# A change to a kernel

A Trainium2 kernel in raw Bass. Each change is traced through the code before it is run; then its result is given, and at the end why.

## The inputs

From the reference program:

~~~python
D_MODEL = 1024
BATCH = 1
SEQ = 1024
DEPTH = 1
MIX_WIDTH = D_MODEL
RWKV_WIDTH = MIX_WIDTH // 2
RWKV_HEAD_DIM = 64
RWKV_HEADS = RWKV_WIDTH // RWKV_HEAD_DIM
RWKV_DECAY_LORA = 64
RWKV_AAA_LORA = 64
RWKV_GATE_LORA = 128
RWKV_GN_EPS = 64e-5
GLA_WIDTH = MIX_WIDTH - RWKV_WIDTH
GLA_HEADS = 4
GLA_DV = GLA_WIDTH // GLA_HEADS
GLA_DK = GLA_DV // 2
GLA_KEY_WIDTH = GLA_HEADS * GLA_DK
GLA_GATE_LORA = 16
GLA_GATE_TEMP = 16.0
GLA_CHUNK = 64
CONV_WIDTH = 3
PLE_DIM = 256
D_FF = -(-8 * D_MODEL // (3 * 256)) * 256
NORM_EPS = 1e-6
RWKV_SPLITS = (RWKV_WIDTH, 2 * RWKV_WIDTH, 3 * RWKV_WIDTH,
               3 * RWKV_WIDTH + 2 * RWKV_DECAY_LORA,
               3 * RWKV_WIDTH + 2 * RWKV_DECAY_LORA + RWKV_AAA_LORA)
RWKV_IN_WIDTH = RWKV_SPLITS[-1] + RWKV_GATE_LORA
GLA_SPLITS = (2 * GLA_KEY_WIDTH + GLA_WIDTH, 2 * GLA_KEY_WIDTH + 2 * GLA_WIDTH)
GLA_IN_WIDTH = GLA_SPLITS[-1] + 2 * GLA_GATE_LORA
IN_WIDTH = RWKV_IN_WIDTH + GLA_IN_WIDTH
CHUNK = 64
def setup_inputs(seed=0):
    out = dict(first_inputs(seed))
    for name, value in second_inputs(seed + 1).items():
        if name != "x":
            out[name + "_2"] = value
    return out
def setup_inputs(seed=0):
    import zlib
    import numpy as np
    out = dict(_drawn_inputs(seed))
    spreads = {}
    factors = {'rwkv_ln_b': 5.726,
     'gla_a_up': 2.943,
     'ple_gate_b': 8.0,
     'ada_b_2': 3.321,
     'norm_gains_2': 7.216}
    for name, (base, spread) in spreads.items():
        noise = np.random.default_rng([zlib.crc32(name.encode()), seed]).standard_normal(out[name].shape)
        drawn = base * np.exp(spread * noise) if base else spread * noise
        out[name] = __import__('jax').numpy.asarray(drawn.astype(out[name].dtype))
    for name, factor in factors.items():
        out[name] = (out[name] * factor).astype(out[name].dtype)
    return out
~~~

## The kernel

This version passes the check below. Parts that the changes do not touch are left out, as marked.

~~~python
from contextlib import ExitStack
import numpy as np
import concourse.bass as bass
from concourse import mybir
P = 128
T = 1024
D = 1024
KD = D // P
HALF = 512
FF = 2816
NF = FF // P
HEAD_PAIRS = 4
BLK = 128
NBLK = T // BLK
CH = 64
# ... lines 16 to 84 left out
    def sem(self, name):
        self.sems.append(self.nc.alloc_semaphore(name=name))
        return self.sems[-1]
# ... lines 88 to 91 left out
def cst(core, name, n=0):
    a = CONST[name] + n
    return core.const[:, a * P:(a + 1) * P] if a < N_STAY else core.rows[:, (a - N_STAY) * P:(a - N_STAY + 1) * P]
# ... lines 95 to 102 left out
class Marks:
    def __init__(self, sem, names):
        self.sem, self.names, self.next = sem, names, 0
    def begin(self, engine):
        engine.sem_inc(self.sem, 1)
    def before(self, turn):
        return self.sem, turn * len(self.names) + 1
# ... lines 110 to 113 left out
    def by(self, name, turn=0):
        return self.sem, turn * len(self.names) + (self.names.index(name) + 2)
# ... lines 116 to 118 left out
def vec(core, name, n=0):
# ... lines 120 to 157 left out
    def __init__(self, core, ctx, name, weights, first=0):
        self.core, self.name, self.weights, self.first, self.kt = core, name, weights, first, weights.shape[2] // P
# ... lines 160 to 173 left out
def dense(core, name, w, act_hi, act_lo, segments, act_epilogue, dve_epilogue=None, pool_epilogue=None,
# ... lines 175 to 179 left out
    with ExitStack() as ctx:
        acc = ctx.enter_context(nc.psum_tensor(f"{name}_acc", [P, 2, T], F32))
        filled, drained, other_loaded = (core.sem(f"{name}_{x}") for x in ("filled", "drained", "other_loaded"))
        block = ctx.enter_context(nc.Block())
# ... lines 184 to 231 left out
        def _(pe):
            def body(m, r, kind):
# ... lines 234 to 237 left out
                for k in range(kt):
                    for part, x in ((w_hi, act_hi), (w_hi, act_lo), (w_lo, act_hi)):
                        for h in range(2):
                            mm = pe.matmul(acc[:, slot, h * HALF:(h + 1) * HALF], part[:, slot, k],
# ... lines 242 to 248 left out
def joint(core, name, y, y_gain, h, gain, shift, hi, lo, store=None, load=None, ahead=None,
# ... lines 250 to 254 left out
    with ExitStack() as ctx:
        sq = ctx.enter_context(nc.sbuf_tensor(f"{name}_sq", [P, slots, HALF], F32))
        tmp = ctx.enter_context(nc.sbuf_tensor(f"{name}_tmp", [P, slots, HALF], F32))
        root = ctx.enter_context(nc.sbuf_tensor(f"{name}_root", [P, len(groups), n_blocks], F32))
        sums = ctx.enter_context(nc.psum_tensor(f"{name}_sums", [P, len(groups), HALF], F32))
        rs = ctx.enter_context(nc.psum_tensor(f"{name}_rs", [P, len(groups), HALF], F32))
# ... lines 261 to 267 left out
        block = ctx.enter_context(nc.Block())
# ... lines 269 to 314 left out
        def _(pe):
            count = 0
            for n in range(len(groups)):
                for m in range(KD):
                    pe.wait_ge(sq_ready, count + 1)
                    for b in range(n_blocks):
                        mm = pe.matmul(sums[:, n, b * P:(b + 1) * P], sq[:, count % slots, b * P:(b + 1) * P],
# ... lines 322 to 326 left out
                for b in range(n_blocks):
                    mm = pe.matmul(rs[:, n, b * P:(b + 1) * P], root[:, n, b:b + 1].to_broadcast([P, P]),
# ... lines 329 to 397 left out
class Modulation:
    def __init__(self, core, ctx, name, dram_ada, c, mod, first, per_step, n_part=6):
        sb = lambda n, shape: ctx.enter_context(core.nc.sbuf_tensor(f"{name}_{n}", shape, F32))
        self.core, self.dram_ada, self.c, self.mod, self.first = core, dram_ada, c, mod, first
        self.ada, self.part = sb("ada", [P, 2, KD, P]), sb("ada_part", [P, n_part, P])
        self.sums = ctx.enter_context(core.nc.psum_tensor(f"{name}_mod", [P, 3 * KD], F32))
        self.loaded = [core.sem(f"{name}_ada_loaded{s}") for s in range(2)]
        self.added, self.used, self.taken, self.scaled = (core.sem(f"{name}_ada_{s}") for s in ("added", "used", "taken", "scaled"))
# ... lines 406 to 437 left out
def gla_project(core, w, xn_hi, xn_lo, z, away, dram_ada, c, mod, dram_const, dram_a_up):
    nc = core.nc
    two = range(2)
    n_tiles = NZG
    with ExitStack() as ctx:
        def sb(name, shape):
            return ctx.enter_context(nc.sbuf_tensor(f"gp_{name}", shape, F32))
# ... lines 445 to 449 left out
        acc = ctx.enter_context(nc.psum_tensor("gp_acc", [P, 2, T], F32))
        side = ctx.enter_context(nc.psum_tensor("gp_side", [P, 3, HALF], F32))
        lora, sums = z[:, 12], z[:, 12:16]
        sem = lambda name: core.sem(f"gp_{name}")
# ... lines 454 to 459 left out
        block = ctx.enter_context(nc.Block())
# ... lines 461 to 619 left out
def gla_mix(core, dram_const, z, y, w):
# ... lines 621 to 624 left out
    two, heads = range(2), range(4)
    with ExitStack() as ctx:
        def sb(name, shape):
            return ctx.enter_context(nc.sbuf_tensor(f"gm_{name}", shape, F32))
# ... lines 629 to 649 left out
        loaded, zeroed, y_taken = core.sem("gm_loaded"), core.sem("gm_zeroed"), core.sem("gm_y_taken")
# ... lines 651 to 664 left out
        block = ctx.enter_context(nc.Block())
        def at(d, j):
            return j if d == 0 else NBLK - 1 - j
        def tokens(d, j):
            return slice(at(d, j) * BLK, at(d, j) * BLK + BLK)
# ... lines 670 to 741 left out
        def _(pe):
            pe_made.begin(pe)
            pe_out.begin(pe)
            def mm(out, lhs, moving, start=True):
                return pe.matmul(out, lhs, moving, start=start, stop=True, skip_group_check=True)
# ... lines 747 to 770 left out
            def scores(j, n):
                pe.wait_ge(*dve_made.by(f"qk{n}", j))
                q, k = (lambda rows, i, own, a=a: ring[rows, slot(j, n), a, i, own] for a in two)
                if n in low_levels:
                    if j:
                        pe.wait_ge(*dve_made.by("masked", j - 1))
                    ins = low_scores(n, q, k)
                else:
                    s = LEVELS[n]
                    if n == 5 and j:
                        pe.wait_ge(*act_high.by("high", j - 1))
                    for i in two:
                        for b in range(BLK // s):
                            keys, queries = (slice(c * s, c * s + s) for c in (b, b ^ 1))
                            for par in two:
                                rows = slice(64 * par, 64 * par + 64)
                                ins = mm(high_of[keys, par, i, queries], k(rows, i, keys), q(rows, i, queries))
                ins.then_inc(*pe_made(f"score{n}"))
# ... lines 789 to 801 left out
            def from_states(j):
                pe.wait_ge(*(dve_made.by("state", j - 1) if j else (zeroed, 1)))
                if j:
                    pe.wait_ge(y_taken, j)
# ... lines 806 to 846 left out
        def _(dve):
# ... lines 848 to 851 left out
            def level_diff(j, n):
# ... lines 853 to 856 left out
                if j * len(LEVELS) + n >= n_ring:
                    before, level = ring_user(j, n)
                    dve.wait_ge(*pe_made.by(f"score{level}", before))
# ... lines 860 to 870 left out
            def state_factors(j, d):
                dve.wait_ge(*act_made.by(f"to_end{d}", j))
                x = qk_s[:, j % 2, d].rearrange("p a i t -> p (a i) t")
                dve.tensor_tensor(x, x, z[:, 0:4, tokens(d, j)], ALU.mult).then_inc(*dve_made(f"qk_s{d}"))
            def level_factors(j, n):
                dve.wait_ge(*act_made.by(f"exp{n}", j))
                x = ring[:, slot(j, n)].rearrange("p a i t -> p (a i) t")
                dve.tensor_tensor(x, x, z[:, 0:4, tokens(0, j)], ALU.mult).then_inc(*dve_made(f"qk{n}"))
# ... lines 879 to 901 left out
            def add_outputs(j):
                dve.wait_ge(*pe_out.by("out", j))
                dve.wait_ge(y_taken, j)
                for d in two:
                    out = y_of[:, :, :, tokens(d, j)]
                    ins = dve.tensor_tensor(out, out, ps_o[:, :, d], ALU.add)
                ins.then_inc(y_taken, 1)
            for j in range(NBLK):
# ... lines 910 to 915 left out
                for n in levels:
# ... lines 917 to 919 left out
                    if n == 3 and j > NBLK // 2:
                        add_outputs(j - 1)
                    if n == 4:
# ... lines 923 to 928 stand in the diff
    with ExitStack() as ctx:
        def sb(name, shape):
            return ctx.enter_context(nc.sbuf_tensor(f"rp_{name}", shape, F32))
        edge = sb("edge", [P, 2, T + 2])
        share = sb("share", [P, 2, NZR])
        ka_rest = sb("ka_rest", [P, HEAD_PAIRS])
# ... lines 935 to 937 left out
        rate = sb("rate", [P, T])
        modulation = Modulation(core, ctx, "rp", dram_ada, c, mod, 3 * KD, (2, 2, 2, 2, 2, 2, 2, 2, 2, 1, 2, 1, 2), 4)
        k_factor = sb("k_factor", [P, T])
        acc = ctx.enter_context(nc.psum_tensor("rp_acc", [P, 2, T], F32))
        side = ctx.enter_context(nc.psum_tensor("rp_side", [P, 3, HALF], F32))
        gla_squares, gla_scale = [z[:, m] for m in range(4)], z[:, 14]
        cum = [[z[:, n + d] for d in two] for n in (0, 2, 8, 10)]
# ... lines 945 to 951 stand in the diff
        tanh_ready, rates_copied, squared, unit_made = (sem(x) for x in ("tanh_ready", "rates_copied", "squared", "unit_made"))
        act_took, dve_took, kk_scaled, kk_rooted = sem("act_took"), sem("dve_took"), sem("kk_scaled"), sem("kk_rooted")
        cum_ready, kk_ready, b_ready, factor_ready, k_ready = (
            sem(f"{x}_ready") for x in ("cum", "kk", "b", "factor", "k"))
        cum_kept, kk_kept, b_kept = ([sem(f"{x}{i}_kept") for i in pairs] for x in ("cum", "kk", "b"))
        block = ctx.enter_context(nc.Block())
# ... lines 958 to 963 left out
        hooks = {(1, 1): both_halves("gla_sum"),
# ... lines 965 to 969 left out
                 (8, 1): both_halves("rate", 0),
                 (9, 0): spread_units("kk_spread", 0, 0), (9, 1): spread_units("kk_spread", 0, 1),
                 (10, 0): both_halves("rate", 1), (10, 1): both_halves("rate", 2),
# ... lines 973 to 978 left out
        def taken(*unit):
            n = units.index(unit) + 1
            own = unit[0] in by_act
            return act_took if own else dve_took, sum((u[0] in by_act) == own for u in units[:n])
        def bank(*unit):
# ... lines 984 to 989 left out
        def _(sp):
# ... lines 991 to 993 left out
            def keep_cum(i):
                for d in two:
                    sp.wait_ge(cum_ready, i * 2 + d + 1)
                    sp.dma_start(row(i, 3 * d), cum[i][d]).then_inc(cum_kept[i], 16)
            def keep_kk(i):
                sp.wait_ge(kk_ready, i + 1)
                sp.dma_start(row(i, 1), kk[i]).then_inc(kk_kept[i], 16)
            def keep_b(i):
                sp.wait_ge(b_ready, i + 1)
                sp.dma_start(row(i, 2), b[i]).then_inc(b_kept[i], 16)
# ... lines 1004 to 1012 left out
            for s in range(NZR):
                if s + 3 < NZR:
                    load_weights(s + 3)
                if s == 3:
                    sp.wait_ge(mixed, 2)
                    sp.dma_start(z[64:128, 13, HALF:T], z[0:64, 13, HALF:T]).then_inc(rates_copied, 16)
                if s in (3, 4, 7, 9):
                    keep_cum((3, 4, 7, 9).index(s))
                if s in (10, 12):
                    keep_kk(s - 10)
                    keep_kk(s - 9)
# ... lines 1024 to 1029 stand in the diff
                sp.wait_ge(b_kept[i], 16)
        @block.scalar
        def _(act):
            def weights_hi(s):
# ... lines 1034 to 1036 left out
                if s == 0:
                    for k in range(0, KD, 2):
                        act.copy(w.w_hi[:, 0, k:k + 2], w.raw[:, 0, k:k + 2]).then_inc(first_hi, 1)
                    act.wait_ge(first_hi, KD // 2)
                    act.sem_inc(w.hi_ready, 1)
                else:
                    act.copy(w.w_hi_of(s), w.raw[:, s % 2]).then_inc(w.hi_ready, 1)
            def drain(s):
# ... lines 1045 to 1047 left out
                act.activation(edge[:, s % 2, 1:T + 1], acc[:, s % 2], ACT.Identity, scale=share[:, 1, ORDER[s]:ORDER[s] + 1]
# ... lines 1049 to 1061 left out
            def removal_rate(i):
# ... lines 1063 to 1065 left out
                for hf in two:
                    act.wait_ge(*made("rate", i, hf))
                    act.activation(half(rate, hf), bank("rate", i, hf), ACT.Sigmoid, bias=vec(core, "a0", i)
                                   ).then_inc(act_took, 1)
                act.wait_ge(*taken("rate", i, 1))
# ... lines 1071 to 1074 left out
            def square(i):
                act.wait_ge(mixed, i + 3)
                if i in (1, 2):
                    act.wait_ge(cum_kept[0], 32)
# ... lines 1079 to 1083 left out
            for s in range(NZR):
# ... lines 1085 to 1115 left out
                if s == 8:
                    decay_rates(3, 1)
                if s == 10:
                    removal_rate(1)
# ... lines 1120 to 1125 stand in the diff
                dve.wait_ge(w.hi_ready, s + 1)
                dve.tensor_tensor(w.lo_of(s), w.raw[:, s % 2], w.w_hi_of(s).bitcast(F32), ALU.subtract).then_inc(w.lo_ready, 1)
            def mix(s):
                out = z[:, PLACE[ORDER[s]]]
# ... lines 1130 to 1132 left out
            def scale_gla(m, hf):
                dve.wait_ge(*made("gla_spread", m, hf))
                y = half(y_gla[:, m], hf)
                dve.scalar_tensor_tensor(y, y, vec(core, "gla_norm"), bank("gla_spread", m, hf), ALU.mult, ALU.mult
                                         ).then_inc(dve_took, 1)
            def gate_gla(m):
                dve.wait_ge(*taken("gla_spread", m, 1))
                dve.tensor_tensor(y_gla[:, m], y_gla[:, m], z[:, 8 + m], ALU.mult).then_inc(gla_gated, 1)
            def accumulate(i):
                for d in two:
                    dve.wait_ge(*taken("decay", i, d, 1))
                    x = cum[i][d] if d == 0 else cum[i][d][:, ::-1]
                    mask = keep[:, 0:T] if d == 0 else keep[:, T:0:-1]
                    dve.tensor_tensor_scan(x, mask, x, 0.0, ALU.mult, ALU.add).then_inc(cum_ready, 1)
            def removal_keys(i, hf):
                dve.wait_ge(*made("kk_spread", i, hf))
                if i == 1:
                    dve.wait_ge(cum_kept[2], 32)
                if i == 2:
                    dve.wait_ge(kk_kept[0], 16)
                    dve.wait_ge(b_ready, 1)
                if i == 3:
                    dve.wait_ge(cum_kept[3], 32)
                dve.scalar_tensor_tensor(half(kk[i], hf), half(z[:, 4 + i], hf), vec(core, "k_k", i), bank("kk_spread", i, hf),
                                         ALU.mult, ALU.mult).then_inc(dve_took, 1)
            def both_removal_keys(i):
                for n in (i, i + 1):
                    dve.wait_ge(*taken("kk_spread", n, 1))
                    dve.sem_inc(kk_ready, 1)
            def removal(i):
                dve.wait_ge(kk_ready, i + 1)
                dve.wait_ge(*taken("rate", i, 1))
                if i:
                    dve.wait_ge(*((cum_kept[3], 32) if i == 1 else (b_kept[i - 1], 16)))
                else:
                    dve.wait_ge(cum_kept[2], 32)
                dve.scalar_tensor_tensor(b[i], kk[i], -1.0, rate[:, :], ALU.mult, ALU.mult).then_inc(b_ready, 1)
# ... lines 1170 to 1178 left out
            for s in range(NZR):
# ... lines 1180 to 1202 left out
                if s == 3:
                    dve.wait_ge(*taken("gla_sum", 1))
# ... lines 1205 to 1210 left out
                if s == 7:
                    for hf in two:
                        dve.wait_ge(*made("norm", hf))
                        dve.tensor_scalar(half(kk_scale, hf), bank("norm", hf), 1e-24, None, ALU.max).then_inc(dve_took, 1)
                        dve.wait_ge(*taken("norm", hf))
                        dve.sem_inc(kk_scaled, 1)
# ... lines 1217 to 1224 left out
        def _(pool):
            def around(s):
# ... lines 1227 to 1230 left out
                if place in (2, 3):
                    pool.wait_ge(cum_kept[1], 32)
                if place == 8:
                    pool.wait_ge(kk_kept[1], 16)
                    pool.wait_ge(b_ready, 2)
                if place == 9:
                    pool.wait_ge(b_kept[0], 16)
                if place == 10:
                    pool.wait_ge(kk_kept[3], 16)
                    pool.wait_ge(b_ready, 4)
                if place == 11:
                    pool.wait_ge(b_kept[3], 16)
                x = edge[:, s % 2]
                pool.tensor_tensor(z[:, place], x[:, 0:T], x[:, 2:T + 2], ALU.add).then_inc(summed, 1)
# ... lines 1245 to 1257 left out
        def _(pe):
# ... lines 1259 to 1313 left out
            def first_tile():
                for k in range(KD):
                    pe.wait_ge(first_hi, k // 2 + 1)
# ... lines 1317 to 1371 left out
def rwkv_mix(core, dram_const, z, mod, gains, prepared):
    nc = core.nc
    levels = range(1, 6)
    n_groups, n_turns = 2, NBLK
    heads = two = range(2)
    chunks = [slice(0, CH), slice(CH, P)]
    with ExitStack() as ctx:
        def sb(name, shape):
            return ctx.enter_context(nc.sbuf_tensor(f"rw_{name}", shape, F32))
        masks = sb("masks", [P, 1 + 2 + 1 + 10, P])
        eye = masks[:, 0, 0:CH]
        both_scores = masks[:, 1:3]
# ... lines 1384 to 1392 stand in the diff
        beta = sb("beta", [P, 2, 2, BLK])
        queried = sb("queried", [P, 2, 2, 2, 2, BLK])
        alpha, rho = queried[:, :, :, :, 0], queried[:, :, :, :, 1]
        beta_end = sb("beta_end", [P, 2, 2, BLK])
        kappa_end = sb("kappa_end", [P, 2, 2, BLK])
        decay = sb("decay", [P, 3, 2, 2, 2])
        beta_tok = sb("beta_tok", [P, 2, 2, 2, BLK])
        kappa_tok = sb("kappa_tok", [P, 2, 2, 2, BLK])
        v_tok = sb("v_tok", [P, 2, 2, 2, BLK])
# ... lines 1402 to 1413 left out
        state_kept = sb("state_kept", [P, 2, 2, CH])
        ps = ctx.enter_context(nc.psum_tensor("rw_ps", [P, 8, 512], F32))
        F0, LX, LT, R0, Y0 = 0, 2, 3, 4, 6
# ... lines 1417 to 1423 stand in the diff
            s = 2 ** n
            first, to_next = (s, 4 * CH - s) if transposed else (0, 4 * CH + s)
            return bass.AP(tensor=a.tensor, offset=a.offset + first,
                           ap=[a.ap[0], [to_next, 2], [2 * s, 4 * CH // (2 * s)], [1, s]])
        def joined_one(a, n, half):
            return a.rearrange("p (b two s) -> p b two s", two=2, s=2 ** n)[:, :, half]
        def compact(bank, first, n):
            return ps[:, bank, first:first + 4 * CH].rearrange("p (d k s) -> p d k s", d=2, s=2 ** n)
# ... lines 1432 to 1441 stand in the diff
            return slice(h * CH, (h + 1) * CH)
        def upto(d):
            return e_rho[:, d, :, :, 1:CH + 1] if d == 0 else e_rho[:, d, :, :, 0:CH]
        def before(d):
            return e_rho[:, d, :, :, 0:CH] if d == 0 else e_rho[:, d, :, :, 1:CH + 1]
# ... lines 1447 to 1454 left out
        def token_banks(n):
            return ps[:, F0:F0 + 2, n * 4 * CH:(n + 1) * 4 * CH].rearrange("p h (a t) -> p h a t", t=CH)
        def by_step(a, m):
            return a[:, ::-1] if m else a[:, :]
        act_exp = Marks(core.sem("rw_act_exp"), ["e_rho", "e_beta", "decay"])
        act_front = Marks(core.sem("rw_act_front"), ["beta_tok", "kappa_tok", "v_tok", "nv"])
        pool_front = Marks(core.sem("rw_pool_front"), ["beta", "kappa", "alpha", "rho", "beta_end", "kappa_end",
                                                       "mp_eye", "xt0"])
        dve_front = Marks(core.sem("rw_dve_front"), ["beta0", "beta1", "kappa0", "kappa1", "x"])
        pe_front = Marks(core.sem("rw_pe_front"), ["beta0", "beta1", "kappa0", "kappa1", "beta_tok", "kappa_tok",
# ... lines 1465 to 1475 left out
        def cum_of(t, d):
            return fed[t // 2 % 2][:, t % 2, d, 4 * d:4 * d + 2]
        def kk_of(t, d):
            return fed[t // 2 % 2][:, t % 2, d, 2 - 2 * d:4 - 2 * d]
        def b_of(t, d):
            return fed[t // 2 % 2][:, t % 2, d, 4 - 2 * d:6 - 2 * d]
# ... lines 1482 to 1485 left out
        def _(sp):
            def feed(t):
                if t >= 4:
                    sp.wait_ge(*pool_front.by("rho", t - 4))
                g, j = divmod(t, n_turns)
                for d in two:
                    sp.dma_start(fed[t // 2 % 2][:, t % 2, d], prepared[:, g, 2 * d:2 * d + 6, tokens(d, j)]
# ... lines 1493 to 1500 stand in the diff
                feed(t)
        @blk.scalar
        def _(act):
# ... lines 1504 to 1510 stand in the diff
                for d in range(2):
                    ins = act.activation(upto(d), by_chunk(cum_of(t, d)), ACT.Exp, scale=-DECAY)
                ins.then_inc(*act_exp("e_rho"))
                if t:
                    act.wait_ge(*pe_front.by("kappa1", t - 1))
                    act.wait_ge(*pool_front.by("kappa_end", t - 1))
                for d in range(2):
                    ins = act.activation(e_beta[:, d], cum_of(t, d), ACT.Exp, scale=DECAY)
                ins.then_inc(*act_exp("e_beta"))
                act.wait_ge(*act_exp.by("e_rho", t))
                if t >= 3:
                    act.wait_ge(*pool_made.by("kept1", t - 3))
                act.copy(decay[:, t % 3, 0], e_rho[:, 0, :, :, CH])
                act.copy(decay[:, t % 3, 1], e_rho[:, 1, :, :, 0]).then_inc(*act_exp("decay"))
            def beta_out(t, par):
                act.wait_ge(*pe_front.by("beta_tok", t))
                act.copy(by_head(beta_tok[:, par]), token_banks(0)).then_inc(*act_front("beta_tok"))
            def kappa_out(t, par):
                act.wait_ge(*pe_front.by("kappa_tok", t))
                act.copy(by_head(kappa_tok[:, par]), token_banks(1)).then_inc(*act_front("kappa_tok"))
            def v_out(t, par):
                act.wait_ge(*pe_front.by("v_tok", t))
                act.copy(by_head(v_tok[:, par]), token_banks(0)).then_inc(*act_front("v_tok"))
            def nv_out(t, last_read):
                act.wait_ge(*pe_front.by("nv", t))
                if last_read is not None:
                    act.wait_ge(*last_read)
                act.copy(flat(nv), ps[:, F0 + 1]).then_inc(*act_front("nv"))
# ... lines 1539 to 1544 left out
            def turn(g, j, t, par, ahead):
# ... lines 1546 to 1562 left out
                if j < n_turns // 2:
                    act.wait_ge(*pe_made.by("y1", t))
                    if g and j == 0:
                        act.wait_ge(y_taken, t)
                    for d in two:
                        ins = act.copy(by_chunk(y[:, :, tokens(d, j)]).rearrange("p q c t -> p c q t"), y_psum(d))
                    ins.then_inc(y_taken, 1)
            turns(turn)
        @blk.gpsimd
        def _(pool):
# ... lines 1573 to 1575 left out
            pool.memset(e_rho[:, 1, :, :, CH:CH + 1], 1.0).then_inc(cleared, 1)
            eyes = eye.rearrange("p (a t) -> p a t", a=1)
            def factors(g, j, t):
                pool.wait_ge(*act_exp.by("e_beta", t))
                if t:
                    pool.wait_ge(*pe_front.by("kappa1", t - 1))
                    pool.wait_ge(*pool_front.by("beta_end", t - 1))
                for d in two:
                    ins = pool.tensor_tensor(beta[:, d], b_of(t, d), e_beta[:, d], ALU.mult)
                ins.then_inc(*pool_front("beta"))
                pool.wait_ge(*pool_front.by("beta", t))
                for d in two:
                    ins = pool.tensor_tensor(kappa[:, d], z[:, 4 + 2 * g:6 + 2 * g, tokens(d, j)], e_beta[:, d], ALU.mult)
                ins.then_inc(*pool_front("kappa"))
            def queries(g, j, t, par):
                pool.wait_ge(*act_exp.by("e_rho", t))
                pool.wait_ge(cleared, 1)
                if t >= 2:
                    pool.wait_ge(*pe_made.by("ya1", t - 2))
                for d in two:
                    ins = pool.tensor_tensor(by_chunk(alpha[:, par, d]), by_chunk(kk_of(t, d)), before(d), ALU.mult)
                ins.then_inc(*pool_front("alpha"))
                for d in two:
                    ins = pool.tensor_tensor(by_chunk(rho[:, par, d]), by_chunk(z[:, 2 * g:2 * g + 2, tokens(d, j)]), upto(d),
                                             ALU.mult)
                ins.then_inc(*pool_front("rho"))
            def ends(t):
                last = decay[:, t % 3].rearrange("p d q (c a) -> p (d q c) a", a=1).to_broadcast([P, 8, CH])
                pool.wait_ge(*act_exp.by("decay", t))
                if t:
                    pool.wait_ge(*pe_front.by("kappa_tok", t - 1))
                pool.wait_ge(*pool_front.by("kappa", t))
                for name, src, dst in (("beta_end", beta, beta_end), ("kappa_end", kappa, kappa_end)):
                    pool.tensor_tensor(dst[:, :].rearrange("p d q (c t) -> p (d q c) t", c=2),
                                       src[:, :].rearrange("p d q (c t) -> p (d q c) t", c=2), last, ALU.mult
                                       ).then_inc(*pool_front(name))
            def kept(t, m, state_made):
                pool.wait_ge(*state_made)
                pool.wait_ge(*act_exp.by("decay", t))
                pool.tensor_tensor(state_kept[:, :], state[:, :], decay_of(t, m), ALU.mult).then_inc(*pool_made(f"kept{m}"))
            def first_inverse(t, par):
                whole_mp = mp[:, par].rearrange("p d h q t -> p (d h q) t")
                pool.wait_ge(*dve_front.by("beta1", t))
                pool.tensor_tensor(whole_mp, whole_mp, eyes.to_broadcast([P, 8, CH]), ALU.add).then_inc(*pool_front("mp_eye"))
                pool.wait_ge(*pool_front.by("mp_eye", t))
                if t:
                    pool.wait_ge(*pe_made.by("xx1", t - 1))
                pool.tensor_tensor(xt0[:, :].rearrange("p d h q t -> p d (h q) t"),
                                   mp[:, par].rearrange("p d h q t -> p d (h q) t"),
# ... lines 1625 to 1631 stand in the diff
            factors(0, 1, 1)
            def turn(g, j, t, par, ahead):
                if ahead:
                    queries(*divmod(t + 1, n_turns), t + 1, 1 - par)
# ... lines 1636 to 1644 left out
        def _(pe):
            for made in (pe_front, pe_made):
                made.begin(pe)
            def mm(out, lhs, moving, start=True):
                return pe.matmul(out, lhs, moving, start=start, stop=True, skip_group_check=True)
            def by_chunks(n, lhs, moving):
                for d in two:
                    for q in two:
                        for h in heads:
                            for c in two:
# ... lines 1655 to 1666 stand in the diff
                return by_chunks(n, lambda h, d, q, c: tile_of_pair(d, q)[rows_of(h), chunks[c]],
                                 lambda h, d, q, c: eye[rows_of(h)])
            def front_beta(t, par, d, banks_free):
                pe.wait_ge(*pool_front.by("rho", t))
                if banks_free is not None:
                    pe.wait_ge(*banks_free)
                if d:
                    pe.wait_ge(*dve_front.by("beta0", t))
                scores(d, beta, par).then_inc(*pe_front(f"beta{d}"))
            def front_kappa(t, par, d):
                pe.wait_ge(*dve_front.by(("beta1", "kappa0")[d], t))
# ... lines 1678 to 1684 stand in the diff
                pe.wait_ge(*act_front.by("beta_tok", t))
                turned(1, lambda d, q: kappa_end[:, d, q]).then_inc(*pe_front("kappa_tok"))
            def front_v(g, j, t):
                pe.wait_ge(*act_front.by("kappa_tok", t))
                turned(0, lambda d, q: z[:, 8 + 2 * g + q, tokens(d, j)]).then_inc(*pe_front("v_tok"))
            def front_nv(t, par):
                pe.wait_ge(*act_front.by("v_tok", t))
                for m in two:
                    for h in heads:
                        for q in two:
                            for c, at in enumerate(chunks):
                                o = (m * 4 + h * 2 + q) * CH
                                ins = mm(ps[at, F0 + 1, o:o + CH], ak[at, par, c ^ m, h, q],
# ... lines 1698 to 1707 stand in the diff
            front_nv(0, 0)
            def from_state(t, par, m):
                for q in two:
                    for h in heads:
                        for c, at in enumerate(chunks):
                            ins = mm(ps[at, R0 + h, q * CH:(q + 1) * CH], alpha[rows_of(h), par, c ^ m, q, at],
                                     state[rows_of(h), c ^ m, q], start=(q == 0))
                for q in two:
                    for h in heads:
                        for c, at in enumerate(chunks):
                            ins = mm(ps[rows_of(h), R0 + c, 3 * P + q * CH:3 * P + (q + 1) * CH],
                                     kappa_tok[at, par, c ^ m, q, rows_of(h)], v_tok[at, par, c ^ m, q, rows_of(h)],
                                     start=False)
                ins.then_inc(*pe_made(f"rhs{m}"))
            def state_to_output(t, par, m):
                if m:
                    pe.wait_ge(*pe_made.by("y0", t))
                for q in two:
                    for h in heads:
                        for c, at in enumerate(chunks):
                            ins = mm(ps[rows_of(h), Y0 + c, (m * 2 + q) * CH:(m * 2 + q + 1) * CH],
                                     state[rows_of(h), c ^ m, q], rho[rows_of(h), par, c ^ m, q, at],
# ... lines 1730 to 1754 left out
            def turn(g, j, t, par, ahead):
                for n in levels:
                    if n == 1:
                        pe.wait_ge(*dve_front.by("x", t))
# ... lines 1759 to 1792 left out
                    if n == 1:
                        if t:
                            pe.wait_ge(y_taken, t)
# ... lines 1796 to 1825 left out
        def _(dve):
            for made in (dve_front, dve_made, dve_zero, dve_bonus):
# ... lines 1828 to 1830 left out
            dve.wait_ge(mod_ready, 1)
            own = core.vec[:, VEC["gains2"]:VEC["gains2"] + 4 * KD].rearrange("p (a k) -> p a k", k=KD)
            for half in range(2):
                shift, scale, gate = (mod[:, (3 * half + n) * KD:(3 * half + n + 1) * KD] for n in range(3))
# ... lines 1835 to 1840 stand in the diff
                ins = dve.tensor_copy(mx[:, n].rearrange("p d h q t -> p (d h q) t"), eyes.to_broadcast([P, 8, CH]))
            ins.then_inc(eyes_ready, 1)
# ... lines 1843 to 1851 stand in the diff
                dve.wait_ge(*pool_front.by("xt0", t))
                if t:
                    dve.wait_ge(*dve_made.by("xt4", t - 1))
                dve.transpose(flat(x), flat(xt0)).then_inc(*dve_front("x"))
# ... lines 1856 to 1865 left out
            def bonus(g, j, t):
                dve.wait_ge(*pool_front.by("rho", t))
                blocks = slice(NBLK - 1 - j, j + 1, 2 * j + 1 - NBLK)
                for q in two:
                    i = 2 * g + q
                    r, k = (z[:, m].rearrange("p (n t) -> p n t", t=BLK)[:, blocks] for m in (i, 4 + i))
# ... lines 1872 to 1879 left out
            def turn(g, j, t, par, ahead):
# ... lines 1881 to 1912 left out
                if j >= n_turns // 2:
                    dve.wait_ge(*pe_made.by("y1", t))
                    dve.wait_ge(y_taken, t)
# ... lines 1916 to 1920 left out
                    ins.then_inc(y_taken, 1)
# ... lines 1922 to 1924 left out
def rwkv_finish(core, dram_const, dram_lora, z, y_gla, ext, ext_r, ahead):
    nc = core.nc
    with ExitStack() as ctx:
# ... lines 1928 to 1930 left out
        core.rows = ext[:, 39:41].rearrange("p b t -> p (b t)")
        ps = ctx.enter_context(nc.psum_tensor("rf_ps", [P, 8, 512], F32))
# ... lines 1933 to 1939 left out
        block = ctx.enter_context(nc.Block())
# ... lines 1941 to 1961 left out
        def _(pe):
            def product(lhs, rhs, first_bank, **flags):
                for hf in range(2):
                    mm = pe.matmul(ps[0:lhs.shape[-1], first_bank + hf], lhs, rhs[:, hf * HALF:(hf + 1) * HALF], **flags)
# ... lines 1966 to 2045 left out
        self.first, self.made, self.bank, self.by_act, self.by_dve, self.before = {}, [], {}, {}, {}, {}
# ... lines 2047 to 2087 left out
        def sb(name, shape):
            return ctx.enter_context(core.nc.sbuf_tensor(f"be_{name}", shape, F32))
# ... lines 2090 to 2125 left out
class HalfJoint:
    def __init__(self, core, sems, s, ps, plan, before, y, y_ready, y_gain, h, h_loaded=None, norm=False, gain=None,
                 shift=None, x=None, x_free=None):
        self.core, self.sems, self.s, self.ps, self.plan = core, sems, s, ps, plan
# ... lines 2130 to 2190 left out
    def pe(self, pe, at):
        plan, s, sems = self.plan, self.s, self.sems
        for stage, (sum_at, spread_at) in enumerate(((plan.sum_y, plan.spread_y), (plan.sum_h, plan.spread_h))):
            if sum_at == at:
# ... lines 2195 to 2198 left out
                for b in range(HALF // P):
                    mm = pe.matmul(self.ps[:, 4, 4 * stage + b:4 * stage + b + 1], s.total[:, b * P:(b + 1) * P],
                                   cst(self.core, "ones")[:, 0:1], start=True, stop=True)
                mm.then_inc(sems.summed, 1)
            if spread_at == at:
                pe.wait_ge(sems.recip, self.n_sums + stage + 1)
                for b in range(HALF // P):
                    mm = pe.matmul(self.ps[:, 5 + stage, b * P:(b + 1) * P],
# ... lines 2207 to 2280 left out
def back_end(core, a, big, big_r, ext, ext_r, w, gains, out):
# ... lines 2282 to 2284 left out
    with ExitStack() as ctx:
        s = BackScratch(core, ctx)
        ps = ctx.enter_context(nc.psum_tensor("be_ps", [P, 8, HALF], F32))
# ... lines 2288 to 2300 left out
        block = ctx.enter_context(nc.Block())
# ... lines 2302 to 2411 left out
        def _(pe):
# ... lines 2413 to 2418 left out
            def whole(n, x, x_ready=None, joint=None, at=None):
                bank, slot = steps.bank[n, 0], n % 3
# ... lines 2421 to 2423 left out
                for k in range(KD):
# ... lines 2425 to 2428 left out
                    for i, (part, xs) in enumerate(((w.hi[:, slot], x[0]), (w.hi[:, slot], x[1]), (w.lo(slot), x[0]))):
                        mm = pe.matmul(ps[:, bank], part[:, k * P:(k + 1) * P], xs(k), start=(k == 0 and i == 0),
# ... lines 2431 to 2435 left out
            def swiglu(f, half, x_ready):
# ... lines 2437 to 2440 left out
                for j in range(NF):
# ... lines 2442 to 2444 left out
                    for m in range(KD):
                        if j == 0 or m == 0:
                            enter(n, m)
                        for i, (part, x) in enumerate(((w.hi[:, slot], hi), (w.hi[:, slot], lo), (w.lo(slot), hi))):
                            mm = pe.matmul(ps[:, m], part[:, m * P:(m + 1) * P], x, start=(j == 0 and i == 0),
# ... lines 2450 to 2452 left out
            def embedding(n, half):
                slot = n % 3
                pe.wait_ge(p_lo_made, half + 1)
                for g in range(4):
                    enter(n, g)
                    for k in range(2):
                        at = slice((2 * g + k) * P, (2 * g + k + 1) * P)
                        for i, (part, x) in enumerate(((w.hi[:, slot], p_hi), (w.hi[:, slot], p_lo), (w.lo(slot), p_hi))):
                            mm = pe.matmul(ps[:, steps.bank[n, g]], part[:, at], x[:, k, cols(half)],
# ... lines 2462 to 2700 left out
def build(nc, a, out):
    with ExitStack() as ctx:
        core = Core(nc, ctx)
        core.vec = ctx.enter_context(nc.sbuf_tensor("vec", [P, NVEC], F32))
        core.const = ctx.enter_context(nc.sbuf_tensor("const", [P, N_STAY * P], F32))
# ... lines 2706 to 2711 left out
        prepared = nc.dram_tensor("rwkv_prepared", (P, 2, 8, T), F32, kind="Internal").ap()
# ... lines 2713 to 2795 left out
~~~

## The check

Each version is built for the chip and then run in the instruction-level simulator with its race detector on. The run must end, and the outputs must be finite and agree with the reference within bounds. A version can fail by a data race, a semaphore race, a deadlock, NaN or inf, wrong values, a read of memory that it has not written, or a refusal by the build. The simulator fills memory that was never written with NaN and refuses most reads of bytes that still belong to an earlier tile.

## Change 1, to the kernel above

~~~diff
--- before.py
+++ after.py
@@ -923,6 +923,13 @@
                         next_state(j)
                 masked(j)
             add_outputs(NBLK - 1)
+def turn_tokens(d, j):
+    n = j if d == 0 else NBLK - 1 - j
+    return slice(n * BLK, (n + 1) * BLK)
+def fed_pair(pieces):
+    return pieces.rearrange("p (s d k t) -> p s d k t", s=2, d=2, k=6)
+def first_fed(z):
+    return fed_pair(z[:, 12:15].rearrange("p a t -> p (a t)"))
 def rwkv_project(core, w, xn_hi, xn_lo, z, y_gla, dram_ada, c, mod, dram_const, dram_lora, prepared):
     nc = core.nc
     two, pairs = range(2), range(HEAD_PAIRS)
@@ -945,7 +952,7 @@
         squares, kk_scale = [z[:, n] for n in (15, 0, 1, 14)], z[:, 15]
         kk, b = [z[:, n] for n in (14, 8, 14, 10)], [z[:, n] for n in (9, 11, 11, 11)]
         sem = lambda name: core.sem(f"rp_{name}")
-        first_hi = sem("first_hi")
+        first_hi, fed_early, exp_table = sem("first_hi"), sem("fed_early"), sem("exp_table")
         filled, edged, summed, mixed = (sem(x) for x in ("filled", "edged", "summed", "mixed"))
         ready, lora_loaded, keep_loaded, spread_loaded = (sem(x) for x in ("ready", "lora_loaded", "keep_loaded", "spread_loaded"))
         gla_squared, gla_scaled, gla_gated = sem("gla_squared"), sem("gla_scaled"), sem("gla_gated")
@@ -1024,6 +1031,17 @@
                     keep_b(s - 10)
                 if s in (11, 13):
                     keep_b(s - 10)
+            for i in (0, 1):
+                sp.wait_ge(cum_kept[i], 32)
+                sp.wait_ge(kk_kept[i], 16)
+                sp.wait_ge(b_kept[i], 16)
+            sp.wait_ge(kk_kept[2], 16)
+            sp.wait_ge(*taken("rate", 3, 1))
+            fed = first_fed(z)
+            for t in two:
+                for d in two:
+                    sp.dma_start(fed[:, t, d], prepared[:, 0, 2 * d:2 * d + 6, turn_tokens(d, t)]).then_inc(fed_early, 16)
+            sp.wait_ge(fed_early, 64)
             for i in pairs:
                 sp.wait_ge(cum_kept[i], 32)
                 sp.wait_ge(kk_kept[i], 16)
@@ -1120,6 +1138,7 @@
                 if s == 12:
                     removal_rate(3)
             drain(NZR - 1)
+            act.activation(ka_rest[:, 0:1], cst(core, "ones")[:, 0:1], ACT.Exp).then_inc(exp_table, 1)
         @block.vector
         def _(dve):
             def weights_lo(s):
@@ -1384,9 +1403,7 @@
         pairs_t = masks[:, 3].rearrange("p (d t) -> p d t", d=2)
         level_mask = masks[:, 4:14].rearrange("p (n a) t -> p n (a t)", a=2)
         y = sb("y", [P, 2, T])
-        def fed_pair(pieces):
-            return pieces.rearrange("p (s d k t) -> p s d k t", s=2, d=2, k=6)
-        fed = (fed_pair(z[:, 12:15].rearrange("p a t -> p (a t)")), fed_pair(sb("fed", [P, 3 * T])[:, :]))
+        fed = (first_fed(z), fed_pair(sb("fed", [P, 3 * T])[:, :]))
         e_rho = sb("e_rho", [P, 2, 2, 2, CH + 1])
         e_beta = sb("e_beta", [P, 2, 2, BLK])
         kappa = e_beta
@@ -1417,7 +1434,8 @@
         loaded, levels_loaded = core.sem("rw_loaded"), core.sem("rw_levels_loaded")
         fed_loaded = [core.sem(f"rw_fed{s}_loaded") for s in range(4)]
         cleared, mod_ready, eyes_ready = core.sem("rw_cleared"), core.sem("rw_mod_ready"), core.sem("rw_eyes_ready")
-        y_taken = core.sem("rw_y_taken")
+        y_taken, first_queried = core.sem("rw_y_taken"), core.sem("rw_first_queried")
+        first_banks = {"beta0": 0, "beta1": 4, "kappa0": 6, "kappa1": 2}
         def flat(a):
             return a.rearrange("p d h q t -> p (d h q t)")
         def joined(a, n, transposed=False):
@@ -1432,10 +1450,7 @@
         def compact_one(bank, rows, first, n, d, h, q):
             at = first + (d * 4 + h * 2 + q) * (CH // 2)
             return ps[rows, bank, at:at + CH // 2].rearrange("p (b s) -> p b s", s=2 ** n)
-        def block(d, j):
-            return j if d == 0 else NBLK - 1 - j
-        def tokens(d, j):
-            return slice(block(d, j) * BLK, (block(d, j) + 1) * BLK)
+        tokens = turn_tokens
         def by_chunk(a):
             return a.rearrange("p q (c t) -> p q c t", c=2)
         def rows_of(h):
@@ -1493,8 +1508,6 @@
                                  ).then_inc(fed_loaded[t % 4], 16)
             at = CONST["eye64"] * P
             sp.dma_start(masks[:, 0:4].rearrange("p a t -> p (a t)"), dram_const[:, at:at + 4 * P]).then_inc(loaded, 16)
-            feed(0)
-            feed(1)
             sp.dma_start(masks[:, 4:14].rearrange("p a t -> p (a t)"), dram_const[:, at + 4 * P:at + 14 * P]
                          ).then_inc(levels_loaded, 16)
             for t in range(2, n_groups * n_turns):
@@ -1504,7 +1517,8 @@
             for made in (act_exp, act_front, act_made):
                 made.begin(act)
             def exps(t):
-                act.wait_ge(fed_loaded[t % 4], t // 4 * 32 + 32)
+                if t >= 2:
+                    act.wait_ge(fed_loaded[t % 4], (t + 2) // 4 * 32)
                 if t:
                     act.wait_ge(*pool_front.by("rho", t - 1))
                 act.wait_ge(*act_exp.before(t))
@@ -1625,7 +1639,10 @@
                                    pairs_t.rearrange("p d (a t) -> p d a t", a=1).to_broadcast([P, 2, 4, CH]), ALU.mult
                                    ).then_inc(*pool_front("xt0"))
             factors(0, 0, 0)
-            queries(0, 0, 0, 0)
+            pool.wait_ge(cleared, 1)
+            pool.wait_ge(first_queried, 4)
+            pool.sem_inc(*pool_front("alpha"))
+            pool.sem_inc(*pool_front("rho"))
             ends(0)
             pool.wait_ge(loaded, 16)
             first_inverse(0, 0)
@@ -1655,12 +1672,12 @@
                                 o = n * 4 * CH + d * 2 * CH + q * CH
                                 ins = mm(ps[chunks[c], F0 + h, o:o + CH], lhs(h, d, q, c), moving(h, d, q, c))
                 return ins
-            def scores(d, key, par):
+            def scores(d, key, par, bank=F0):
                 for q in two:
                     for h in heads:
                         for c in two:
                             o = d * 4 * CH + q * P
-                            ins = mm(ps[chunks[c], F0 + h, o:o + P], key[rows_of(h), d, q, chunks[c]],
+                            ins = mm(ps[chunks[c], bank + h, o:o + P], key[rows_of(h), d, q, chunks[c]],
                                      queried[rows_of(h), par, d, q, :, chunks[c]])
                 return ins
             def turned(n, tile_of_pair):
@@ -1678,7 +1695,7 @@
                 scores(d, kappa, par).then_inc(*pe_front(f"kappa{d}"))
             def front_beta_tok(t):
                 pe.wait_ge(*pool_front.by("beta_end", t))
-                pe.wait_ge(*dve_front.by("kappa1", t))
+                pe.wait_ge(*dve_front.by("kappa1" if t else "beta0", t))
                 turned(0, lambda d, q: beta_end[:, d, q]).then_inc(*pe_front("beta_tok"))
             def front_kappa_tok(t):
                 pe.wait_ge(*pool_front.by("kappa_end", t))
@@ -1698,10 +1715,13 @@
                                          v_tok[at, par, c ^ m, q, rows_of(h)])
                 ins.then_inc(*pe_front("nv"))
             pe.wait_ge(loaded, 16)
+            pe.wait_ge(*pool_front.by("beta", 0))
+            pe.wait_ge(first_queried, 4)
             for d in two:
-                front_beta(0, 0, d, None)
+                scores(d, beta, 0, first_banks[f"beta{d}"]).then_inc(*pe_front(f"beta{d}"))
+            pe.wait_ge(*pool_front.by("kappa", 0))
             for d in two:
-                front_kappa(0, 0, d)
+                scores(d, kappa, 0, first_banks[f"kappa{d}"]).then_inc(*pe_front(f"kappa{d}"))
             front_beta_tok(0)
             front_kappa_tok(0)
             front_v(0, 0, 0)
@@ -1835,6 +1855,12 @@
                 dve.scalar_tensor_tensor(gains[:, 3 * half], scale, 1.0, own[:, 2 * half], ALU.add, ALU.mult)
                 dve.tensor_copy(gains[:, 3 * half + 1], shift)
                 dve.tensor_tensor(gains[:, 3 * half + 2], gate, own[:, 2 * half + 1], ALU.mult).then_inc(mod_ready, 1)
+            dve.wait_ge(*act_exp.by("e_rho", 0))
+            dve.wait_ge(cleared, 1)
+            for d in two:
+                dve.tensor_tensor(by_chunk(alpha[:, 0, d]), by_chunk(kk_of(0, d)), before(d), ALU.mult).then_inc(first_queried, 1)
+                dve.tensor_tensor(by_chunk(rho[:, 0, d]), by_chunk(z[:, 0:2, tokens(d, 0)]), upto(d), ALU.mult
+                                  ).then_inc(first_queried, 1)
             dve.wait_ge(loaded, 16)
             eyes = eye.rearrange("p (a t) -> p a t", a=1)
             for n in range(5):
@@ -1843,9 +1869,10 @@
             def front_out(t, par, name):
                 d = int(name[-1])
                 dst = (by_beta if name[:-1] == "beta" else by_kappa)[:, par, d]
+                bank = F0 if t else first_banks[name]
                 dve.wait_ge(*pe_front.by(name, t))
                 dve.tensor_tensor(dst.rearrange("p h q k t -> p h q (k t)"),
-                                  ps[:, F0:F0 + 2, d * 4 * CH:(d + 1) * 4 * CH].rearrange("p h (q t) -> p h q t", q=2),
+                                  ps[:, bank:bank + 2, d * 4 * CH:(d + 1) * 4 * CH].rearrange("p h (q t) -> p h q t", q=2),
                                   both_scores[:, d].rearrange("p (a b t) -> p a b t", a=1, b=1).to_broadcast([P, 2, 2, P]),
                                   ALU.mult).then_inc(*dve_front(name))
             def front_x(t):
~~~

### Trace

1. Hunks in order.
 - Module level: `turn_tokens`, `fed_pair` and `first_fed(z)` (a view of z slots 12 to 14).
 - `rwkv_project`: new semaphores `fed_early`, `exp_table`.
 - Its SP stream: waits, then four DMAs from `prepared` into z 12:15, `fed_early` to 64.
 - Its ACT stream: one last Exp into `ka_rest[:, 0:1]`.
 - `rwkv_mix`: `fed[0] = first_fed(z)`; new `first_queried`, `first_banks`; `tokens = turn_tokens`; `feed(0)` and `feed(1)` removed.
 - ACT `exps`: fed wait only from t=2, new threshold.
 - Pool: `queries(0,0,0,0)` replaced by two waits and two bare `sem_inc` on `pool_front`.
 - PE: `scores` takes a bank; turn 0 uses banks 0, 4, 6, 2; `front_beta_tok(0)` waits for `beta0`.
 - DVE: computes the first alpha and rho, four increments of `first_queried`; `front_out` reads the chosen bank.

2. Early DMA source. Group 0, by `z[:, 2 * g:2 * g + 2]`, is pairs 0 and 1. Each is covered by `cum_kept[i]` 32, `kk_kept[i]` 16, `b_kept[i]` 16. d=0 takes pieces 0:6, d=1 takes 2:8, the slices of the later `feed`. The body of `row` is left out. A full count of 16 per DMA means landed data, as the Trainium skill's DMA page states, and two DMAs for the cum pieces give 32.

3. Early DMA destination, z 12 to 14. Who still uses z14? `kk[0]` and `kk[2]` live there. Their keep DMAs are waited for. DVE also reads `kk[2]` in `removal(2)`, which increments `b_ready` to 3. SP runs `if s in (11, 13): keep_b(s - 10)`, so `keep_b(3)` waits for `b_ready` 4 first. Slot 13 feeds the rate products; `taken("rate", 3, 1)` follows the last of them, and the matmuls complete in order. The decay products precede `cum_ready` 8, waited for in `keep_cum(3)`. The mixing into 12 and 13 is largely left out, but SP has waited for `mixed` 2 at `s == 3`.

4. `fed_early`: 4 × 16 = 64, waited for on SP before the block ends. Shapes: 3 × 1024 = 3072 = 2·2·6·128; each DMA is [P, 6, 128] on both sides.

5. Exp into `ka_rest[:, 0:1]`: can a reader of column 0 still run? The factor lines are left out; column 0 serves pair 0, whose use of `rate` must end before `removal_rate(1)` refills `rate`, and ACT has passed `removal_rate(3)`. The output is never used. `exp_table` has no waiter. No fault is visible.

6. Fed thresholds: (t+2)//4·32 gives t=2: 32, t=3: 32, t=4: 32, t=5: 32, t=6: 64, t=15: 128. Slots 0 and 1 get their first load at t=4 and 5, slots 2 and 3 at t=2 and 3. All match. Last: t=14 gives 128, the fourth load of slot 2 (t=2, 6, 10, 14).

7. Reuse of fed[0]: `feed(4)` waits for `pool_front.by("rho", 0)`. Pool raises that mark only after `first_queried` 4, so DVE's reads of `kk_of(0, d)` are over; b was read for the awaited beta mark if the count is honest (step 11).

8. DVE queries. They wait for `e_rho` turn 0 and `cleared`, and read z 0:2 for r. Both inputs start at partition 0, so the quadrant rule is met. `exps(1)` waits for rho 0 before refilling `e_rho`. Four in-order increments, two waits for exactly 4. DVE waits on nothing of Pool's marks here, so no cycle: ACT turn 0 needs no fed wait, DVE goes on, PE scores follow.

9. PSUM. beta0 in banks 0,1 columns 0:256; beta1 in 4,5 columns 256:512; kappa0 in 6,7 columns 0:256; kappa1 in 2,3 columns 256:512. DVE reads bank 0,1 while PE writes 4,5: different banks. `front_beta_tok(0)` rewrites banks 0,1 after `beta0` was drained; DVE then reads only 4 to 7 and 2,3. kappa_tok waits for ACT's beta_tok, v_tok for kappa_tok, nv for v_tok. Turn 0 begins with `pe.wait_ge(*dve_front.by("x", t))`, and x follows kappa1 in that count, so banks 2 to 7 are drained before reuse. Clean.

10. PE waits at start: `pool_front.by("beta", 0)` is value 2, `first_queried` 4, then `pool_front.by("kappa", 0)` is value 3. Before the change PE waited for rho (value 5), with alpha and rho made by Pool engine instructions after kappa.

11. Is value 3 proof that kappa is written? Pool's stream: begin makes 1; the beta instruction on completion makes 2; Pool waits for that; the two kappa `tensor_tensor` are issued, the last with `.then_inc(*pool_front("kappa"))`; then `pool.wait_ge(cleared, 1)`, `pool.wait_ge(first_queried, 4)`, `pool.sem_inc(*pool_front("alpha"))`, `pool.sem_inc(*pool_front("rho"))`. The Trainium skill's PSUM page distinguishes engine instructions from sequencer-only semaphore operations: a standalone increment waits only for earlier dispatch, not completion. Is there a wait for kappa between? None: `cleared` comes from the earlier memset, and `first_queried` comes from DVE, which depends on `e_rho` and `cleared`, not on kappa. So with `first_queried` at 4 while kappa runs, the alpha increment makes 3 and rho makes 4 before kappa completes. PE's wait for kappa at 3 can be met by alpha's increment, and `ends(0)`'s `pool.wait_ge(*pool_front.by("kappa", t))` likewise.

12. Does anything else hold it? The passing code's bare increments each follow a wait for their own engine work: `act.wait_ge(first_hi, KD // 2)` before `act.sem_inc(w.hi_ready, 1)`, `dve.wait_ge(*taken("norm", hf))` before `dve.sem_inc(kk_scaled, 1)`. This one lacks it. The consequence would also be PE reading `kappa` (which aliases `e_beta`) too early, but the ambiguous increment comes first.

13. Remaining: `block(d, j)` is removed; printed lines use only `tokens`. Space growth is nil.

14. Weighing: data placement, banks, thresholds and the early DMA close. The open point is the pair of bare increments on `pool_front`, unordered with kappa's increment on the same semaphore. This ambiguity stands on every schedule in which nothing orders them, so a detector of semaphore races should report it. The main doubt is whether the simulator orders a bare increment after the Pool's earlier instruction. Forecast: a semaphore race.

Verdict before the run: it fails with a semaphore race (chance of passing: 27 in 100).

### Result

The version failed with a data race.

~~~text
RaceCondition: Single-core race (core 0)
READ(rw_e_beta) without proper synchronization with prior op WRITE(rw_e_beta) which is Pool instruction #85, but this READ is only synchronized with Pool instructions through #84.
Prior Instruction I-6577 :  PL TensorTensor wait:S[rw_pool_front]>=2 out=[dt.float32@rw_e_beta_set:[[512, 128], [1, 256]]] in=[dt.float32@big_set+4096:[[20480, 128], [1024, 2], [1, 128]], dt.float32@rw_e_beta_set:[[512, 128], [1, 256]]] op=AluOpType.mult 
Current Instruction I-6586 :  PL TensorTensor out=[dt.float32@rw_kappa_end_set:[[512, 128], [1, 512]]] in=[dt.float32@rw_e_beta_set:[[512, 128], [1, 512]], dt.float32@rw_decay_set:[[24, 128], [1, 8], [0, 64]]] op=AluOpType.mult  update:S[rw_pool_front]++1
~~~

## Trying a fix

Step 11 found it: I-6577, Pool #85, is kappa's second product; I-6586, kappa_end, reads it synchronized only through #84. Kappa must be awaited before the bare increments. Likewise `front_nv(0, 0)` lost the `kappa1` wait that `front_beta_tok(0)` carried; `ak` likely holds that result.

~~~diff
--- before.py
+++ after.py
@@ -1642,4 +1642,5 @@
             pool.wait_ge(cleared, 1)
             pool.wait_ge(first_queried, 4)
+            pool.wait_ge(*pool_front.by("kappa", 0))
             pool.sem_inc(*pool_front("alpha"))
             pool.sem_inc(*pool_front("rho"))
@@ -1707,4 +1708,5 @@
             def front_nv(t, par):
                 pe.wait_ge(*act_front.by("v_tok", t))
+                pe.wait_ge(*dve_front.by("kappa1", t))
                 for m in two:
                     for h in heads:
~~~

Before the bare increments the count can reach 3 only through kappa's own completion; alpha and rho then make 4 and 5, so both waits for kappa mean finished writes. The wait in `front_nv` orders its reads after DVE's `kappa1`; DVE needs only PE's earlier `kappa1` scores for that, so no cycle is visible. Left-out readers that relied on the old order remain the main risk, a modest one. Chance of passing: 82 in 100.

The patched version passed the check.

The run confirms that the two added waits pass the check together; a chip was not tried. The Pool wait cures the reported fault. The wait in `front_nv` rests on a guess at left-out lines and was never tested alone; after turn 0 it repeats a wait of `front_beta_tok`. One slip in the cause: I-6577 is not "kappa's second product" but the d=0 one, with `big_set+4096` unshifted and `wait:S[rw_pool_front]>=2`. Nothing of the change is given up.

## Why change 1 failed

The deciding rule is from the Trainium skill's PSUM page: a sequencer-only semaphore operation waits for dispatch, not completion. Before the change, alpha and rho were raised by Pool engine instructions issued after kappa.

A chip can be harmed too (not run): PE's `pe.wait_ge(*pool_front.by("kappa", 0))` has the same hole, across engines. For the named Pool pair alone, each core reads its own 16 partitions.

The trace in hindsight. Steps 10 and 11 reached the cause, with the right counts. Step 12 then went wrong: "the ambiguous increment comes first". It assumed that the checker reports the increment itself, though step 11 had already shown that the wait in `ends(0)` does not prove kappa. That unprotected read is a data race. Step 14 carried the same assumption into its forecast of a semaphore race. Step 12 is also too broad in saying that the passing code's bare increments "each" follow a wait for their own engine work: `pe_made.begin(pe)` runs a bare `engine.sem_inc(self.sem, 1)` after no wait, and it is safe because no increment of that semaphore comes before it.

Step 9 ended "Clean" after following only PSUM banks. It did not ask what else the old `kappa1` wait in `front_beta_tok` protected. `front_nv` reads `ak`, likely a view of `by_kappa`, which DVE's `front_out` writes for kappa0 and kappa1. With `"kappa1" if t else "beta0"`, nothing printed on the chain beta_tok, kappa_tok, v_tok waits for DVE's kappa1 in turn 0. The patched version adds that wait inside `front_nv`. No run reports this second fault.

To carry over. When a bare increment is put on a counting semaphore, check it against every wait for an earlier count: it is safe when it is ordered after that wait, or after the increments that the wait is meant to count. A wait on the same engine for the earlier count, as in the patch, is one way to order it. When a wait is weakened, list the SBUF reads and writes downstream that relied on it as well as the PSUM banks.
